# A change to a kernel

A Trainium2 kernel in Tile. Each change is traced through the code before it is run; then its result is given, and at the end why.

## The inputs

From the reference program:

~~~python
D_MODEL = 1024
BATCH = 1
SEQ = 512
DEPTH = 1
MEM_LEN = 256
MIX_WIDTH = D_MODEL
HGRN_WIDTH = MIX_WIDTH // 2
MLSTM_WIDTH = MIX_WIDTH - HGRN_WIDTH
HGRN_HEADS = 4
HGRN_HEAD_DIM = HGRN_WIDTH // HGRN_HEADS
MLSTM_HEADS = 4
MLSTM_HEAD_DIM = MLSTM_WIDTH // MLSTM_HEADS
CONV_WIDTH = 5
XATTN_HEADS = 4
XATTN_HEAD_DIM = D_MODEL // XATTN_HEADS
D_FF = 4 * D_MODEL
CHUNK = 64
NORM_EPS = 1e-6
MLSTM_FGATE_BIAS = 3.0
IN_SPLITS = (HGRN_WIDTH, HGRN_WIDTH, HGRN_WIDTH, HGRN_WIDTH, HGRN_WIDTH,
             MLSTM_WIDTH, MLSTM_WIDTH, MLSTM_WIDTH, MLSTM_WIDTH,
             MLSTM_HEADS, MLSTM_HEADS, MLSTM_HEADS, MLSTM_HEADS)
D_IN = 5 * HGRN_WIDTH + 4 * MLSTM_WIDTH + 4 * MLSTM_HEADS
kernel_name = "bidir_hgrn2_mlstm_hybrid_encoder"
_drawn_inputs = setup_inputs
def setup_inputs(seed: int = 0) -> dict:
    key = jax.random.key(seed)
    ks = jax.random.split(key, 20)
    def nrm(k, shape, scale):
        return jax.random.normal(k, shape, jnp.float32) * scale
    def gain(k, shape):
        return 1.0 + 0.05 * jax.random.normal(k, shape, jnp.float32)
    fgate_offset = jnp.concatenate([jnp.zeros((D_IN - 2 * MLSTM_HEADS,), jnp.float32),
                                    jnp.full((2 * MLSTM_HEADS,), MLSTM_FGATE_BIAS, jnp.float32)])
    return {
        "x": nrm(ks[0], (BATCH, SEQ, D_MODEL), 1.0),
        "mem": nrm(ks[1], (BATCH, MEM_LEN, D_MODEL), 1.0),
        "norm_mix": gain(ks[2], (DEPTH, D_MODEL)),
        "norm_xattn": gain(ks[3], (DEPTH, D_MODEL)),
        "norm_mem": gain(ks[4], (DEPTH, D_MODEL)),
        "norm_mlp": gain(ks[5], (DEPTH, D_MODEL)),
        "norm_final": gain(ks[6], (D_MODEL,)),
        "w_in": nrm(ks[7], (DEPTH, D_MODEL, D_IN), D_MODEL ** -0.5),
        "b_in": nrm(ks[8], (DEPTH, D_IN), 0.02) + fgate_offset,
        "hgrn_lb_logits": nrm(ks[9], (2, DEPTH, HGRN_WIDTH), 0.5),
        "hgrn_norm": gain(ks[10], (DEPTH, HGRN_WIDTH)),
        "mlstm_conv_w": nrm(ks[11], (DEPTH, CONV_WIDTH, 2 * MLSTM_WIDTH), CONV_WIDTH ** -0.5),
        "mlstm_conv_b": nrm(ks[12], (DEPTH, 2 * MLSTM_WIDTH), 0.02),
        "mlstm_norm": gain(ks[13], (DEPTH, MLSTM_WIDTH)),
        "w_out": nrm(ks[14], (DEPTH, MIX_WIDTH, D_MODEL), MIX_WIDTH ** -0.5),
        "w_xq": nrm(ks[15], (DEPTH, D_MODEL, D_MODEL), D_MODEL ** -0.5),
        "w_xkv": nrm(ks[16], (DEPTH, D_MODEL, 2 * D_MODEL), D_MODEL ** -0.5),
        "w_xo": nrm(ks[17], (DEPTH, D_MODEL, D_MODEL), D_MODEL ** -0.5),
        "w_up": nrm(ks[18], (DEPTH, D_MODEL, D_FF), D_MODEL ** -0.5),
        "w_down": nrm(ks[19], (DEPTH, D_FF, D_MODEL), D_FF ** -0.5),
    }
def setup_inputs(seed=0):
    import zlib
    import numpy as np
    out = dict(_drawn_inputs(seed))
    spreads = {}
    factors = {'norm_xattn': 8.0,
     'norm_mem': 8.0,
     'hgrn_norm': 2.713,
     'mlstm_conv_b': 8.0,
     'mlstm_norm': 3.136,
     'norm_mlp': 6.197}
    for name, (base, spread) in spreads.items():
        noise = np.random.default_rng([zlib.crc32(name.encode()), seed]).standard_normal(out[name].shape)
        drawn = base * np.exp(spread * noise) if base else spread * noise
        out[name] = __import__('jax').numpy.asarray(drawn.astype(out[name].dtype))
    for name, factor in factors.items():
        out[name] = (out[name] * factor).astype(out[name].dtype)
    return out
~~~

## The kernel

This version passes the check below. Parts that the changes do not touch are left out, as marked.

~~~python
from contextlib import ExitStack
from itertools import chain
import numpy as np
import concourse.bass as bass
import concourse.tile as tile
from concourse import mybir
from concourse._compat import with_exitstack
F32 = mybir.dt.float32
F32R = mybir.dt.float32r
U8 = mybir.dt.uint8
AF = mybir.ActivationFunctionType
ALU = mybir.AluOpType
AX = mybir.AxisListType
PSUM = bass.MemoryType.PSUM
P = 128
S = 512
D = 1024
M = 256
KT = D // P
# ... lines 20 to 34 left out
LEVELS = (1, 2, 4, 8, 16, 32, 64)
def _split_order():
# ... lines 37 to 40 left out
    seq = t("in", 0, 1536) + [("d", "gate", 0, 0)]
    for g in (0, 512, 1024, 2048):
        seq += d("in", g, 2)
    for g in (0, 512, 1024):
        seq += d("in", g + 256, 2)
    seq += d("in", 2304, 2) + d("in", 2560, 2) + d("in", 3072, 2)
    seq += t("in", 0, 3584) + d("in", 4096, 2) + d("in", 4352, 2)
    seq += d("in", 2816, 2) + d("in", 3328, 2)
    seq += d("kv", 0, 8) + t("kv", 0, 1024) + t("kv", 0, 1536)
    seq += t("out", 0, 0) + t("out", 0, 512)
    seq += d("xq", 0, 8)
    seq += t("xo", 0, 0) + t("xo", 4, 512, 2)
    for f in range(4):
        for g in range(2):
            seq += d("up", 1024 * f + 256 * g, 2) + d("up", 1024 * f + 512 + 256 * g, 2)
        seq += [("t", "down", 8 * f + 2 * g + k, 0) for g in range(2) for k in (0, 4)]
        seq += [("t", "down", 8 * f + 2 * g + 4, 512) for g in range(2)]
    seq += [("t", "down", 8 * f + 2 * g, 512) for f in range(4) for g in range(2)]
    seq += t("xo", 0, 512, 2)
    return seq
SEQ = _split_order()
SIDX = {key: i for i, key in enumerate(SEQ)}
NSTREAM = SIDX["d", "up", 0, 0]
@with_exitstack
def trunk(ctx: ExitStack, tc: tile.TileContext, x, mem, wpk, vec, cst, lmask, rmask, rows, out):
# ... lines 66 to 71 stand in the diff
    cnt = [0]
    def nm(s):
        cnt[0] += 1
        return f"{s}_{cnt[0]}"
    def T(tag, w, bufs, dt=F32):
        return (sb if w == 516 else big).tile([P, w], dt, tag=tag, name=nm(tag), bufs=bufs)
    def mmb():
        return psm.tile([P, 512], F32, tag="mm", name=nm("mm"))
    def smb():
        return pss.tile([P, 512], F32, tag="sm", name=nm("sm"))
    def tiny(w):
        return sb.tile([P, w], F32, tag=f"tiny{w}", name=nm("tiny"), bufs=2 if w == 8 else 6)
    def ap(t, off, *dims):
        a = t[:, :]
        return bass.AP(a.tensor, a.offset + off, [list(a.ap[0])] + [list(d) for d in dims])
    A16 = lambda: T("as", 2624, 2)
    A4 = lambda dt=F32: T("a4", 1024, 10, dt)
    T2 = lambda: T("t2", 516, 5)
    G4 = lambda dt=F32: T("gate", 1024, 2, dt)
    RG = lambda: T("rg", 1024, 1)
    VV = lambda: T("vv", 516, 8)
    XT = lambda: [T("xT", 4096, 2, F32R) for _ in range(2)]
    YT1 = lambda dt=F32R: T("yT", 1024, 8, dt)
# ... lines 95 to 102 stand in the diff
    xfull = [xin[t // 2][:, (t % 2) * 1280:(t % 2) * 1280 + 1025] for t in range(4)]
    xtile = [z[:, 0:1024] for z in xfull]
    misc = sb.tile([P, 64], F32, name="misc")
    nh = misc[:, 0:1]
    nh0 = misc[:, 1:2]
    ones = T2()
    gp.memset(ones[:, 0:P], 1.0)
    gp.memset(nh0, -0.5)
    for t in range(4):
        gp.memset(xfull[t][:, 1024:1025], float(np.sqrt(EPS * D)))
    nh_made = sc.activation(nh, nh0, AF.Copy)
    def behind(a, b):
        tc.add_manual_dep(a.ins, b.ins.name, mybir.DependencyInfo(mybir.DependencyClass.NoSync, mybir.DependencyReason.DATA),
                          reason="order of an engine")
# ... lines 117 to 120 left out
    behind(nc.scalar.dma_start(out=cs, in_=cst[:, 0:NC1]), row_load)
# ... lines 122 to 125 left out
    def keep_busy(n):
        for _ in range(n):
# ... lines 128 to 130 left out
    with tc.manual_schedule(engines={mybir.EngineType.PE}):
        keep_busy(6)
        spread(0)
        keep_busy(4)
    def small_setup():
# ... lines 136 to 145 stand in the diff
        sc.activation(le, le, AF.Exp)
        v.reciprocal(lr, le)
        v.tensor_tensor(out=le, in0=le, in1=lr, op=ALU.mult)
        v.tensor_tensor(out=lb[:, 0:8], in0=le, in1=le, op=ALU.subtract)
        v.tensor_scalar(out=lb[:, 8:16], in0=lb[:, 0:8], scalar1=-1.0, scalar2=1.0, op0=ALU.mult, op1=ALU.add)
# ... lines 151 to 153 left out
    selr = sb.tile([P, 8], F32R, name="selr")
    lb = misc[:, 10:26]
    negb = misc[:, 2:10]
    def rstd_of(ss, w, n):
# ... lines 158 to 160 left out
        gp.tensor_tensor(out=r, in0=ms, in1=nh.to_broadcast([P, w]), op=ALU.pow)
# ... lines 162 to 165 left out
    def tick():
        for _ in range(rate[0]):
            tick1()
    def tick1():
        if chains:
            turn[0] += 1
            g = chains[turn[0] % min(2, len(chains))]
            try:
                next(g)
# ... lines 175 to 183 left out
    def load(i):
        if i >= NSTREAM or i in st_tiles:
            return
        t = T("st", 1024, 3)
        nc.sync.dma_start(out=t, in_=wpk[i])
        st_tiles[i] = t
    def split(i):
# ... lines 191 to 194 left out
        hi, lo = T("wh", 1024, 3, F32R), T("wl", 1024, 3, F32R)
        made = split_out(hi, lo, s)
        hl_tiles[i] = (hi, lo)
        return made[1]
    def weights(key):
        i = SIDX[key]
        with (tc.high_priority() if i > 2 else ExitStack()):
# ... lines 202 to 208 stand in the diff
        pe.matmul(ps, lhsT=ah, rhs=bh, start=first, stop=False)
        pe.matmul(ps, lhsT=ah, rhs=bl, start=False, stop=False)
        pe.matmul(ps, lhsT=al, rhs=bh, start=False, stop=last)
    def xk(tiles, n=512):
        o = []
        for k in range(8):
            t = tiles[k // 4]
            b = (k % 4) * 2 * n
            o.append((t[:, b:b + n], t[:, b + n:b + 2 * n]))
        return o
    def proj_d(mat, c0, xs, n=512, count=2):
        for j in range(count):
# ... lines 221 to 227 left out
            yield ps
            tick()
    def proj_t(mat, k0, c0, xs, ntile=4, pre=None, late=False):
        acc = [mmb() for _ in range(ntile)]
        def part(t, q, w):
            for k in range(2):
                kk = 2 * q + k
                xh, xl = xs[kk][0][:, t * P:t * P + P], xs[kk][1][:, t * P:t * P + P]
                z = slice(k * 512, k * 512 + 512)
                mm3(acc[t], xh, xl, w[0][:, z], w[1][:, z], kk == 0, kk == 7)
        for q in range(2 if late else 3):
            w = weights(("t", mat, k0 + 2 * q, c0))
            for t in range(ntile):
                part(t, q, w)
                if t % 2 == 1:
                    tick()
        if pre is not None:
            pre()
        tail = [(q, weights(("t", mat, k0 + 2 * q, c0))) for q in range(2 if late else 3, 4)]
        for t in range(ntile):
            for q, w in tail:
                part(t, q, w)
            yield t, acc[t]
# ... lines 251 to 263 left out
    def x_stat(t):
        ss = tiny(1)
        if t == 0:
            s0, s1 = tiny(1), tiny(1)
            sc.activation(junk[:, 512:1025], xfull[t][:, 512:1025], AF.Square, scale=1.0 / 32, accum_out=s1)
            xg = xfull[t][:, 0:512]
            v.scalar_tensor_tensor(out=junk0[:, 0:512], in0=xg, scalar=1.0 / D, in1=xg, op0=ALU.mult, op1=ALU.mult, accum_out=s0)
            v.tensor_tensor(out=ss, in0=s0, in1=s1, op=ALU.add)
# ... lines 272 to 274 left out
        gp.tensor_tensor(out=rx[t], in0=ss, in1=nh, op=ALU.pow)
# ... lines 276 to 282 left out
    def x_split(t, g):
        p3 = tp[t, g][:, :].rearrange("p (k t) -> p k t", t=P)
        split_out(ap(xT[g], t * P, [1024, 4], [1, P]), ap(xT[g], 512 + t * P, [1024, 4], [1, P]), p3)
    acc_v = [mmb() for _ in range(4)]
# ... lines 287 to 341 left out
    def bias_row(i):
        b = T2()
        nc.sync.dma_start(out=b[:, 0:512], in_=rows[1 + i // 2:2 + i // 2, (i % 2) * 512:(i % 2) * 512 + 512].to_broadcast([P, 512]))
# ... lines 345 to 348 left out
    for t, ps in enumerate(acc_v):
# ... lines 350 to 352 left out
        vh.append(d)
    ys = [None] * 8
    def hgrn_evac(p, which, psums, st):
        for j, ps in psums:
            h = 2 * p + j
            if which == 0:
                sg = T2()
                bq = vc[:, V_Q + h:V_Q + h + 1]
                sc.activation(sg[:, 0:512], ps, AF.Sigmoid, bias=bq)
                qt = T2()
                v.scalar_tensor_tensor(out=qt[:, 0:512], in0=ps, scalar=bq, in1=sg[:, 0:512], op0=ALU.add, op1=ALU.mult)
                st[h] = {"q": qt}
            else:
                dr = which - 1
                s_ = st[h]
# ... lines 368 to 375 left out
                oml, lbc = lb[:, 8 + c:9 + c], lb[:, c:c + 1]
                v.tensor_scalar(out=sg, in0=sg, scalar1=oml, scalar2=lbc, op0=ALU.mult, op1=ALU.add)
                v.tensor_scalar(out=kk, in0=kk, scalar1=oml, scalar2=None, op0=ALU.mult)
    def hgrn_pair(p):
# ... lines 380 to 402 stand in the diff
                                tc.add_manual_dep(mm.ins, o.ins.name,
                                                  mybir.DependencyInfo(mybir.DependencyClass.NoSync, mybir.DependencyReason.DATA),
                                                  reason="both heads together")
        def kcomb(j, L):
            return sc.activation(kc[j].rearrange("p (b e j) -> p b e j", e=2, j=L),
# ... lines 408 to 439 stand in the diff
                for c in range(3):
# ... lines 441 to 448 stand in the diff
                ps = smb()
                for c in range(3):
                    z = slice(c * P, c * P + P)
                    pe.matmul(ps[:, z], lhsT=kT[j][dr][:, z], rhs=vh[dr + c][:, h * P:h * P + P], start=True, stop=True)
                c = 2 * dr
                sc.activation(St[j][dr][:, c * P:c * P + P], ps[:, c * P:c * P + P], AF.Copy)
                for n in range(2):
                    o, c = c, c + (-1 if dr else 1)
                    z = dr * 640 + c * P
                    v.scalar_tensor_tensor(out=St[j][dr][:, c * P:c * P + P], in0=St[j][dr][:, o * P:o * P + P], scalar=f[j][:, z:z + 1],
                                           in1=ps[:, c * P:c * P + P], op0=ALU.mult, op1=ALU.add)
            yield
        outs = []
        for j, h in enumerate(hs):
            ps = smb()
            for t in range(4):
                z = slice(t * P, t * P + P)
                terms = [(A[j][:, z], vh[t][:, h * P:h * P + P])]
                if t > 0:
                    terms.append((q2[j][:, 512 + t * P:640 + t * P], St[j][0][:, t * P - P:t * P]))
                if t < 3:
                    terms.append((q2[j][:, z], St[j][1][:, z]))
                for n, (a, b) in enumerate(terms):
                    pe.matmul(ps[:, z], lhsT=a, rhs=b, start=n == 0, stop=n == len(terms) - 1)
            o = T2()
            sc.activation(o[:, 0:512], ps, AF.Copy)
            outs.append(head_out(o, hst[h]["gate"], V_HN + h, h))
            next(outs[j])
            if j == 1:
                scored.add(p)
            yield
        for g in outs:
            yield from g
    def update(q2, k, f, L):
        nb = 512 // (2 * L)
        qa = ap(q2, 0, [512 + L, 2], [2 * L, nb], [1, L])
        ta = ap(f, 512 + L, [-(512 + L), 2], [2 * L, nb], [0, L])
        op = v.tensor_tensor(out=qa, in0=qa, in1=ta, op=ALU.mult)
        ka = ap(k, 0, [512 + L, 2], [2 * L, nb], [1, L])
        tb = ap(f, L, [512 - L, 2], [2 * L, nb], [0, L])
        v.tensor_tensor(out=ka, in0=ka, in1=tb, op=ALU.mult)
        fa = ap(f, 0, [512, 2], [2 * L, nb])
        fb = ap(f, L, [512, 2], [2 * L, nb])
        v.tensor_tensor(out=fa, in0=fa, in1=fb, op=ALU.mult)
        return [op]
    def head_out(o, gate, gcol, idx):
        junk = T2()
# ... lines 496 to 499 left out
        r, _ = rstd_of(ss, 4, P)
        v.tensor_tensor(out=o[:, 0:512].rearrange("p (t e) -> p t e", e=P),
                        in0=o[:, 0:512].rearrange("p (t e) -> p t e", e=P),
                        in1=r.unsqueeze(2).to_broadcast([P, 4, P]), op=ALU.mult)
        yield
        ps = smb()
# ... lines 506 to 510 left out
        split_out(ys[idx][0], ys[idx][1], gate)
        yield
# ... lines 513 to 516 left out
        ps = mmb()
# ... lines 518 to 524 left out
    def gates_chain():
        grow = ml["grow"]
        ps = smb()
        for t in range(4):
            pe.transpose(ps[:, t * P:t * P + P], grow[:, t * P:t * P + P], ident)
        gt = sb.tile([P, 64], F32, name="gt")
# ... lines 531 to 550 left out
        for _ in range(4):
            yield
# ... lines 553 to 555 left out
        for i, c in enumerate((C_INC, C_SUF, C_ISUF, C_PRE, C_ONE)):
            pe.matmul(pb[:, i * 32:i * 32 + 32], lhsT=tri[:, c:c + P], rhs=lf, start=True, stop=True)
        bd = sb.tile([P, 128], F32, name="bd")
# ... lines 559 to 562 left out
        for dr in range(2):
            v.tensor_tensor(out=bg(0, dr), in0=igd(dr), in1=pg(2 * dr, dr), op=ALU.subtract)
            v.tensor_tensor(out=bg(1, dr), in0=igd(dr), in1=pg(2 * dr + 1, dr), op=ALU.add)
        for dr in range(2):
# ... lines 567 to 569 left out
        yield
        lp = A4()
        gp.memset(lp[:, 0:512], 0.0)
        for dr in range(2):
            v.tensor_copy(ap(lp, dr * 32, [P, 4], [1, 4]), ap(lf, dr * 4, [8, 4], [1, 4]))
            v.tensor_copy(ap(lp, 64 + dr * 32, [P, 4], [1, 4]), igd(dr))
        ps = smb()
# ... lines 577 to 579 left out
        sc.activation(lrow[0:64, 0:512], ps[0:64, :], AF.Copy)
        sc.activation(grow[0:64, 0:512], ps[64:128, :], AF.Copy)
        rm = lp[:, 512:1024]
        nc.sync.dma_start(out=rm[0:64, 0:512], in_=rmask)
        yield
        fm = A4()
        Fr, mr = fm[:, 0:512], fm[:, 512:1024]
        gp.memset(Fr[0:64, 0:512], 0.0)
        gp.memset(mr[0:64, 0:512], 0.0)
        def rows_ap(t, dr):
# ... lines 590 to 592 left out
            return bass.AP(a.tensor, a.offset + 511, [list(a.ap[0]), [-1, 512]])
        for dr in range(2):
            v.tensor_tensor_scan(out=rows_ap(mr, dr), data0=rows_ap(lrow, dr), data1=rows_ap(grow, dr),
                                 initial=0.0, op0=ALU.add, op1=ALU.max)
        yield
        for dr in range(2):
            v.tensor_tensor_scan(out=rows_ap(Fr, dr), data0=rows_ap(rm, dr), data1=rows_ap(lrow, dr),
                                 initial=0.0, op0=ALU.mult, op1=ALU.add)
        yield
        ps = smb()
        for t in range(4):
            pe.transpose(ps[:, t * 64:t * 64 + 64], mr[0:64, t * P:t * P + P], ident[0:64, 0:64])
        em = sb.tile([P, 32], F32, name="em")
        sc.activation(em[:, :].rearrange("p (w g h) -> p w g h", g=2, h=4), ap(ps, 0, [64, 4], [32, 2], [1, 4]), AF.Exp, scale=-1.0)
        ml["em"] = em
        mc = sb.tile([P, 32], F32, name="mc")
        sc.activation(mc[:, :].rearrange("p (w g h) -> p w g h", g=2, h=4), ap(ps, 0, [64, 4], [32, 2], [1, 4]), AF.Copy)
        pm = smb()
        for dr in range(2):
# ... lines 612 to 616 left out
        for dr in range(2):
# ... lines 618 to 634 left out
        for t, ps in proj_t("in", 0, 3584, xs):
# ... lines 636 to 659 left out
    def mlstm_chain(h, gate):
        q, k = mq[h][:, 0:512], mq[h][:, 512:1024]
        St = A16()
# ... lines 663 to 665 left out
        kw = lambda dr: St[:, 1032 + dr * 388:1032 + dr * 388 + 384]
        cst_ = lambda c, dr: St[:, 1032 + dr * 388 + c * 129:1032 + dr * 388 + c * 129 + 129]
        for dr in range(2):
# ... lines 669 to 686 left out
        ps = smb()
# ... lines 688 to 690 left out
        for dr in range(2):
# ... lines 692 to 694 left out
        for dr in range(2):
# ... lines 696 to 698 left out
        for dr in range(2):
# ... lines 700 to 702 left out
        for dr in range(2):
# ... lines 704 to 744 left out
        for j, ps in enumerate(proj_d("in", c0, xs)):
# ... lines 746 to 782 left out
    for t in range(2):
# ... lines 784 to 791 left out
        r, _ = rstd_of(ss, 1, D)
# ... lines 793 to 798 left out
    for k in range(8):
        ps = smb()
# ... lines 801 to 803 left out
        hi, lo = ms[k]
# ... lines 805 to 808 left out
    kT = [A4(F32R) for _ in range(4)]
    for i in range(4):
        for j, ps in enumerate(proj_d("kv", 256 * i, ms, 256)):
            split_out(kT[i][:, j * 512:j * 512 + 256], kT[i][:, j * 512 + 256:j * 512 + 512], ps[:, :256])
    mvx = {}
    for c in range(2):
        for t, ps in proj_t("kv", 0, 1024 + 512 * c, ms, 2):
            d = A4(F32R)
            split_out(d[:, 0:512], d[:, 512:1024], ps)
# ... lines 818 to 827 left out
    def stats(ssum, t, c):
        junk = T2()
        return sc.activation(junk[:, 0:512], xr[t, c], AF.Square, accum_out=ssum[:, 2 * t + c:2 * t + c + 1])
    def proj_res(mat, k0, src, tgt, st, pre=None, late=False):
        for c in range(2):
            for t, ps in proj_t(mat, k0, 512 * c, src, pre=pre if c == 0 else None, late=late and c == 0):
                v.tensor_tensor(out=xr[t, c], in0=ps, in1=xr[t, c], op=ALU.add)
                stats(st, t, c)
                transp(tgt, t, c)
    def transp(tgt, t, c):
        dst, gcol = tgt
        ps = smb()
        for k in range(4):
            pe.transpose(ps[:, k * P:k * P + P], xr[t, c][:, k * P:k * P + P], ident)
        for k in range(4):
            g = vc[:, gcol + 4 * c + k:gcol + 4 * c + k + 1]
            hi = dst[c][:, k * 1024 + t * P:k * 1024 + t * P + P]
            lo = dst[c][:, k * 1024 + 512 + t * P:k * 1024 + 512 + t * P + P]
            sc.activation(hi, ps[:, k * P:k * P + P], AF.Copy, scale=g)
            v.scalar_tensor_tensor(out=lo, in0=ps[:, k * P:k * P + P], scalar=g, in1=hi.bitcast(F32), op0=ALU.mult, op1=ALU.subtract)
    def rstd_tok(st, n=1.0):
        s4 = tiny(4)
        v.tensor_tensor(out=s4[:, :].unsqueeze(2), in0=ap(st, 0, [2, 4], [1, 1]), in1=ap(st, 1, [2, 4], [1, 1]), op=ALU.add)
        ms_ = tiny(4)
        v.tensor_scalar(out=ms_, in0=s4, scalar1=1.0 / D, scalar2=EPS, op0=ALU.mult, op1=ALU.add)
# ... lines 853 to 859 left out
    gp.tensor_tensor(out=esc[:, 0:4], in0=ms1, in1=nh.to_broadcast([P, 4]), op=ALU.pow)
# ... lines 861 to 864 left out
    def xattn_chain(h):
        sp = [smb(), smb()]
        for t in range(4):
            ps = sp[t // 2][:, (t % 2) * 256:(t % 2) * 256 + 256]
            for j in range(2):
                qh, ql = qd[h][j][:, t * P:t * P + P], qd[h][j][:, 512 + t * P:512 + t * P + P]
                kh, kl = kT[h][:, j * 512:j * 512 + 256], kT[h][:, j * 512 + 256:j * 512 + 512]
                mm3(ps, qh, ql, kh, kl, j == 0, j == 1)
        mx, sm, rs = tiny(4), tiny(4), tiny(4)
        prs = []
        for u in range(2):
            v.tensor_reduce(out=mx[:, 2 * u:2 * u + 2], in_=sp[u][:, :].rearrange("p (t k) -> p t k", k=256), op=ALU.max, axis=AX.X)
            v.tensor_tensor(out=mx[:, 2 * u:2 * u + 2], in0=mx[:, 2 * u:2 * u + 2], in1=esc[:, 4 + 2 * u:6 + 2 * u], op=ALU.mult)
            pr = T2()
# ... lines 879 to 886 left out
            prs.append(pr)
        yield
# ... lines 889 to 894 left out
        for j in range(2):
            split_out(pT[:, j * 1024:j * 1024 + 512], pT[:, j * 1024 + 512:j * 1024 + 1024], pp[j])
        yield
        for j in range(2):
# ... lines 899 to 905 left out
            split_out(d[:, 0:512], d[:, 512:1024], ps)
# ... lines 907 to 910 left out
            sa = T2()[:, 0:512]
            if h < 2:
# ... lines 913 to 915 left out
                sc.activation(o, ps, AF.Copy)
                v.tensor_tensor(out=sa[:, 0:256], in0=o[:, 0:256], in1=o[:, 256:512], op=ALU.subtract)
                split_out(y1, z1, sa[:, 0:256])
                sta_o[2 * h + j]["P7"] = (y1, z1)
# ... lines 920 to 924 left out
            s4 = T2()[:, 0:256]
# ... lines 926 to 928 left out
            split_out(ya[:, 0:512], ya[:, 512:1024], sa)
            split_out(y1, z1, s4)
            e["P5"], e["P6"] = [(ya[:, u:u + 256], ya[:, 512 + u:768 + u]) for u in (0, 256)]
            e["P3"] = (y1, z1)
            for u, nme in enumerate(("P2", "P4")):
                e[nme] = (d[:, u * 256:u * 256 + 256], d[:, 512 + u * 256:768 + u * 256])
    of, one = {}, {}
    sta_o = [{} for _ in range(4)]
    JOBS = [(p, g) for p in ("P1", "P7", "P2", "P5", "P6", "P3", "P4") for g in range(2)]
    jobs_hl, sums, q_made = {}, {}, [None]
    def block(f, g, kh, c):
        return SIDX["t", "down" if f >= 0 else "xo", max(f, 0) * 8 + 2 * g + 4 * kh, 512 * c]
    def sum_loads(nme):
        if nme == "T3":
            t2 = [G4()[:, :] for _ in range(2)]
        else:
            t = A16()
            t2 = [t[:, g * 1024:g * 1024 + 1024] for g in range(2)]
        for i, b in enumerate(((0, 1), (1, 1)) if nme == "T3" else ((0, 1), (0, 0))):
            for g in range(2):
                sums[nme, g] = t2[g]
                add_block(t2[g], block(-1, g, *b), i > 0)
    def add_block(dst, idx, accumulate=True):
        kw = dict(accum_op=ALU.add) if accumulate else {}
        return gp.dma_start(out=dst, in_=wpk[idx], **kw)
    PLAIN = {"P1": (0, 0), "P2": (1, 0), "P3": (1, 1)}
    SUMS = {"P6": "T3", "P5": "U", "P7": "T3", "P4": "T3"}
    def job(n):
# ... lines 957 to 959 left out
        if p in PLAIN:
            i = block(-1, g, *PLAIN[p])
            split(i)
            return hl_tiles[i]
        if n not in jobs_hl:
            s_ = sums[SUMS[p], g]
            hi, lo = T("wh", 1024, 3, F32R), T("wl", 1024, 3, F32R)
            made = split_out(hi, lo, s_)
            if n == 2:
                for a, b in zip(made, q_made[0]):
                    behind(a, b)
            jobs_hl[n] = (hi, lo)
            if p == "P7":
                add_block(s_, block(-1, g, 0, 0))
            if p == "P6":
                add_block(s_, block(-1, g, 1, 0))
        return jobs_hl[n]
# ... lines 977 to 1036 stand in the diff
    INTO = {True: INTO, False: {**INTO, "P6": [(2, 1, -1), (0, 1, -1)], "P7": [(2, 1, -1), (2, 0, 1)]}}
    LAST = {True: {("P2", 0, 0), ("P3", 0, 1), ("P4", 2, 0), ("P7", 2, 1)}, False: {("P2", 0, 0), ("P3", 0, 1), ("P4", 2, 0), ("P6", 2, 1)}}
    def by_blocks(st, sta, banks, done, ready=None, after=None):
        mlp = st >= 0
        user = {"P1": 0, "P2": 1, "P5": 2, "P6": 0, "P3": 2, "P7": 0 if mlp else 3, "P4": 0}
        opens = {"P1", "P2", "P5"} if mlp else {"P1", "P2", "P5", "P7"}
        jobs = MORDER[st] if mlp else JOBS
        held = {}
        def product(p, g, u, w, first, end):
            for k in range(2):
# ... lines 1047 to 1049 left out
                fl = dict(skip_group_check=True)
# ... lines 1051 to 1054 left out
            if after is not None:
                after()
        def ahead(n):
            if mlp:
                return mahead(len(JOBS) * st + n)
            with tc.high_priority():
                for m in range(n, n + 3):
                    job(m)
                i = max(hl_tiles)
                for m in range(i + 1, i + 4):
                    load(m)
# ... lines 1066 to 1074 stand in the diff
                done(t0 + u, c, held[user[p]][u], sign, (p, t0, c) in LAST[mlp])
        n = 0
        while n < len(jobs):
            p, g = jobs[n]
            if ready is not None:
# ... lines 1080 to 1082 left out
            if p == "P4":
# ... lines 1084 to 1097 left out
    for h in range(4):
# ... lines 1099 to 1101 left out
        for ps in proj_d("xq", 256 * h, x2):
            d = YT1()
            q_made[0] = split_out(d[:, 0:512], d[:, 512:1024], ps)
            qd[h].append(d)
        chains.append(xattn_chain(h))
    st2 = misc[:, 34:42]
    x3T = XT()
    def heads_in(p, g):
        if (p, g) in (("P1", 1), ("P7", 1), ("P2", 0)):
# ... lines 1111 to 1113 left out
        if (p, g) == ("P5", 0):
            drain()
    later = []
    def after_product():
        for w in list(later):
# ... lines 1119 to 1122 left out
    fx, rt, sraw = {}, {}, [None]
    def add_out(t, c, ps, sign, last):
# ... lines 1125 to 1132 left out
        if (t, c) == (2, 0):
            turn_x2[0] = [smb(), smb()]
            later.append([1, lambda: flip(turn_x2[0], (2,), 0)])
        elif (t, c) == (3, 0):
            later.append([0, lambda: flip(turn_x2[0], (3,), 0)])
            later.append([1, lambda: norm_half(1)])
        elif t % 2:
            later.append([0 if (t, c) == (1, 1) else 3, lambda: flip([smb(), smb()], (t - 1, t), c)])
            if (t, c) == (1, 1):
                later.append([1, lambda: norm_half(0)])
    turn_x2 = [None]
    def flip(banks, ts, c):
        for i, ps in enumerate(banks):
# ... lines 1146 to 1153 left out
        with (tc.high_priority() if (t, c) == (3, 0) else ExitStack()):
            for kk in range(4):
                sc.activation(fx[t // 2, c][:, kk * 256:kk * 256 + 256], banks[kk // 2][:, (kk % 2) * 256:(kk % 2) * 256 + 256], AF.Copy,
# ... lines 1157 to 1162 left out
    def rstd_half(u):
        s2_, m2_ = tiny(2), tiny(2)
        a = ap(st2, 4 * u, [2, 2], [1, 1])
        b = ap(st2, 4 * u + 1, [2, 2], [1, 1])
# ... lines 1167 to 1177 stand in the diff
        v.tensor_tensor(out=z.rearrange("p (k t) -> p k t", t=256), in0=z.rearrange("p (k t) -> p k t", t=256),
                        in1=r.unsqueeze(1).to_broadcast([P, 2, 256]), op=ALU.mult)
    def part_split(p, x, h):
        z = slice(h * 512, h * 512 + 512)
        split_out(xf[p][0][:, z], xf[p][1][:, z], x[:, z])
    def norm_half(u):
        ps = smb()
        for t in range(2):
            pe.transpose(ps[:, t * P:t * P + P], rt[u][:, t:t + 1].to_broadcast([P, P]), ident)
        with tc.high_priority():
            sc.activation(rrow[:, u * 256:u * 256 + 256], ps[:, 0:256], AF.Copy)
            for p, x in ((("P1", fx[0, 0]), ("P2", fx[0, 1])) if u == 0 else (("P5", sraw[0]),)):
# ... lines 1190 to 1198 left out
        split_out(*xf["P3"], x3_)
        split_out(*xf["P6"], d)
# ... lines 1201 to 1203 left out
        split_out(*xf["P7"], x1)
        for h in range(2):
            times_r(x4, 1, h)
        split_out(*xf["P4"], x4)
    for p in range(4):
        sta_o[p]["P1"] = tuple(t[:, 0:256] for t in os_[p])
    ctx.enter_context(tc.manual_schedule(engines={mybir.EngineType.PE}))
    xf = {}
    for i, p in enumerate(("P1", "P2", "P5", "P4")):
        xf[p] = [x3T[i // 2][:, (i % 2) * 2048 + z:(i % 2) * 2048 + z + 1024] for z in (0, 1024)]
    for p in ("P3", "P6", "P7"):
# ... lines 1215 to 1220 stand in the diff
        (nc.scalar if t == 3 else nc.sync).dma_start(out=out[t * P:t * P + P, first * 512:first * 512 + 512], in_=xr[t, first])
        z = xr[t, o]
        ends[t][0] = v.scalar_tensor_tensor(out=z, in0=z, scalar=r, in1=gfin[:, o * 512:o * 512 + 512], op0=ALU.mult, op1=ALU.mult)
        nc.sync.dma_start(out=out[t * P:t * P + P, o * 512:o * 512 + 512], in_=z)
    st3 = misc[:, 42:50]
    pieces, half, ends, s_last = {}, {}, {}, [None]
    def add_to(t, c, ps, sign, fin=False):
# ... lines 1228 to 1232 left out
        if t == 3 and t in pieces:
            behind(s_last[0], added)
            behind(ends[2][1], squared)
        if t not in pieces:
            pieces[t] = c
            half[t] = tiny(1)
            v.tensor_scalar(out=half[t], in0=st3[:, 2 * t + c:2 * t + c + 1], scalar1=1.0 / D, scalar2=EPS, op0=ALU.mult, op1=ALU.add)
# ... lines 1240 to 1242 left out
        s_last[0] = v.tensor_scalar(out=s1, in0=st3[:, 2 * t + c:2 * t + c + 1], scalar1=1.0 / D, scalar2=half[t], op0=ALU.mult, op1=ALU.add)
        if t == 3:
            behind(ends[2][0], s_last[0])
        gp.tensor_tensor(out=r, in0=s1, in1=nh, op=ALU.pow)
        finish(t, r, pieces[t])
    gfin = None
    def up(st):
        A, B, C, y, forms = {}, {}, {}, {}, {}
        fl = dict(skip_group_check=True)
        def square(t, src):
            sc.activation(t, src, AF.Relu)
            sc.activation(t, t, AF.Square)
        def form(p, g, src, buf):
            t = buf(F32R)
            split_out(t[:, 0:512], t[:, 512:1024], src)
            forms[p, g] = t
        def first(g):
            v.tensor_tensor(out=y[3, g], in0=y[2, g], in1=y[3, g], op=ALU.subtract)
            form("P5", g, y[3, g], A4)
        def second(g):
            v.tensor_tensor(out=y[3, g], in0=y[3, g], in1=y[0, g], op=ALU.subtract)
            form("P6", g, y[3, g], A4)
# ... lines 1265 to 1267 left out
        def fourth(g):
            v.tensor_tensor(out=y[0, g], in0=y[0, g], in1=y[2, g], op=ALU.subtract)
            form("P7", g, y[0, g], A4)
        yt = lambda dt: YT1(dt)
        for n, (p, g) in enumerate(MORDER[st]):
            hi, lo = mahead(len(JOBS) * st + n)
            if p == "P1":
                A[g] = smb()
            if p == "P2":
                B[g] = mmb()
            if p == "P5":
                C[g] = mmb()
            ps = B[g] if p == "P2" else C[g] if p in ("P5", "P3") else A[g]
            xh, xl = xf[p]
            for k in range(2):
                o = ps[:, k * 256:k * 256 + 256]
                for kt in range(4):
                    z = slice(k * 512 + kt * P, k * 512 + kt * P + P)
                    m = slice(kt * 256, kt * 256 + 256)
                    new = k == kt == 0 and p in ("P1", "P2", "P5")
                    pe.matmul(o, lhsT=hi[:, z], rhs=xh[:, m], start=new, stop=False, **fl)
                    pe.matmul(o, lhsT=hi[:, z], rhs=xl[:, m], start=False, stop=False, **fl)
                    pe.matmul(o, lhsT=lo[:, z], rhs=xh[:, m], start=False, stop=kt == 3, **fl)
                after_product()
            if p == "P1":
                y[0, g] = msum[g][:, 2048:2560]
                sc.activation(y[0, g], ps, AF.Copy)
# ... lines 1295 to 1298 left out
            elif p == "P5":
                y[3, g] = T2()[:, 0:512]
                sc.activation(y[3, g], ps, AF.Copy)
            elif p == "P6":
                y[1, g] = rrow[:, (1 - g) * 512:(1 - g) * 512 + 512]
                sc.activation(y[1, g], ps, AF.Copy)
            if p in ("P3", "P6") and {("P3", g), ("P6", g)} <= set(MORDER[st][:n + 1]):
# ... lines 1306 to 1309 left out
            if p == "P7":
                v.tensor_tensor(out=y[3, g], in0=y[3, g], in1=ps, op=ALU.subtract)
                square(y[3, g], y[3, g])
                form("P4", g, y[3, g], A4)
            elif p == "P4":
                y[2, g] = T2()[:, 0:512]
# ... lines 1316 to 1321 left out
        sta = [{} for _ in range(4)]
# ... lines 1323 to 1327 left out
        def ready(p, g):
            for at, fn in ((("P5", 0), second), (("P2", 0), third), (("P6", 0), fourth)):
# ... lines 1330 to 1335 left out
    for f in range(4):
        sta, ready = up(2 * f)
        if f == 3:
            gfin = RG()
            nc.sync.dma_start(out=gfin, in_=rows[3:4, :].to_broadcast([P, D]))
        by_blocks(2 * f + 1, sta, (sm2, mm2, sm2), lambda t, c, ps, sign, last: add_to(t, c, ps, sign, f == 3 and last), ready)
def _consts():
# ... lines 1343 to 1355 left out
    lmask = np.zeros((P, len(LEVELS) * P), np.float32)
    for n, L in enumerate(LEVELS):
        lmask[:, n * P:n * P + P] = (tau // (2 * L) == s // (2 * L)) & (tau // L != s // L)
# ... lines 1359 to 1362 left out
def kernel(**inputs):
# ... lines 1364 to 1368 left out
    mats = {"in": g["w_in"][0], "kv": g["w_xkv"][0], "out": g["w_out"][0], "xq": g["w_xq"][0],
            "xo": g["w_xo"][0], "up": g["w_up"][0], "down": g["w_down"][0]}
    b_in = g["b_in"][0]
    wg = np.zeros((D, P), f32)
# ... lines 1373 to 1377 left out
    wpk = np.empty((len(SEQ), P, 1024), f32)
    for i, (kind, m, k0, c0) in enumerate(SEQ):
        W = mats[m]
        if kind == "d":
            wpk[i] = W[:, c0:c0 + P].reshape(8, P, P).transpose(1, 0, 2).reshape(P, 1024)
        else:
            wpk[i] = W[k0 * P:k0 * P + 256, c0:c0 + 512].reshape(2, P, 512).transpose(1, 0, 2).reshape(P, 1024)
# ... lines 1385 to 1412 left out
    for name, a in (("x", x), ("mem", mem), ("wpk", wpk), ("vec", vec), ("cst", cst),
# ... lines 1414 to 1416 left out
        args.append(nc.dram_tensor(f"in_{name}", a.shape, mybir.dt.from_np(a.dtype), kind="ExternalInput").ap())
# ... lines 1418 to 1422 left out
~~~

## The check

Each version is built for the chip and then run in the instruction-level simulator with its race detector on. The run must end, and the outputs must be finite and agree with the reference within bounds. A version can fail by a data race, a semaphore race, a deadlock, NaN or inf, wrong values, a read of memory that it has not written, or a refusal by the build. The simulator fills memory that was never written with NaN and refuses most reads of bytes that still belong to an earlier tile. Tile gives a tile its slot at its first write; tiles of one tag take their slots in the order in which the code first writes them, while other ready work may be reordered; a deadlock over slots is found when the kernel is built.

## Change 1, to the kernel above

~~~diff
--- before.py
+++ after.py
@@ -66,6 +66,7 @@
     nc = tc.nc
     big = ctx.enter_context(tc.tile_pool(name="big", bufs=1))
     sb = ctx.enter_context(tc.tile_pool(name="sb", bufs=1))
+    hbm = ctx.enter_context(tc.tile_pool(name="hbm", bufs=1, space=bass.MemoryType.DRAM))
     psm = ctx.enter_context(tc.tile_pool(name="psm", bufs=4, space=PSUM))
     pss = ctx.enter_context(tc.tile_pool(name="pss", bufs=4, space=PSUM))
     v, sc, gp, pe = nc.vector, nc.scalar, nc.gpsimd, nc.tensor
@@ -95,8 +96,8 @@
     hl = lambda t: (t[:, 0:512], t[:, 512:1024])
     cs = sb.tile([P, NC1], F32, name="cs")
     vc = sb.tile([P, NV], F32, name="vc")
-    NLV = len(LEVELS) - 1
-    lm = sb.tile([P, NLV * 64], U8, name="lm")
+    NLV = len(LEVELS) - 2
+    lm = sb.tile([P, NLV * 32], U8, name="lm")
     ident = cs[:, C_ID:C_ID + P]
     grow1 = RG()
     xin = [A16(), A16()]
@@ -136,10 +137,10 @@
         lmf = A4()
         nc.sync.dma_start(out=vc, in_=vec)
         nc.sync.dma_start(out=lmf[:, 0:len(LEVELS) * P], in_=lmask)
-        for j in range(2):
-            a = lmf[64 * j:64 * j + 64, 64 * j:NLV * P]
-            v.tensor_copy(lm[64 * j:64 * j + 64, :].rearrange("p (l t) -> p l t", t=64),
-                          bass.AP(a.tensor, a.offset, [list(a.ap[0]), [P, NLV], [1, 64]]))
+        for j in range(4):
+            a = lmf[32 * j:32 * j + 32, 32 * j:NLV * P]
+            v.tensor_copy(lm[32 * j:32 * j + 32, :].rearrange("p (l t) -> p l t", t=32),
+                          bass.AP(a.tensor, a.offset, [list(a.ap[0]), [P, NLV], [1, 32]]))
         le, lr = tiny(8), tiny(8)
         lg = vc[:, V_LB:V_LB + 8]
         v.tensor_tensor(out=le, in0=lg, in1=lg, op=ALU.subtract)
@@ -202,7 +203,45 @@
             for n in range(i, i + 3):
                 split(n)
             load(i + 3)
+        for _ in range(0 if i < 4 else 1 + i % 2):
+            next(form_steps, None)
         return hl_tiles[i]
+    mforms = {}
+    def mblock(st, g, kh, c):
+        f = st // 2
+        if st % 2:
+            return wpk[SIDX["t", "down", f * 8 + 2 * g + 4 * kh, 512 * c]]
+        i = SIDX["d", "up", 0, 1024 * f + 512 * c + 256 * g]
+        return wpk[i:i + 2, :, kh * 512:kh * 512 + 512].rearrange("n p c -> p n c")
+    def mfill(eng, dst, st, g, b, accumulate=False):
+        kw = dict(accum_op=ALU.add) if accumulate else {}
+        if st % 2 == 0:
+            dst = dst.rearrange("p (n c) -> p n c", n=2)
+        return eng.dma_start(out=dst, in_=mblock(st, g, *b), max_dma_last_dim=4096, **kw)
+    def make_forms():
+        def steps(st):
+            f = {}
+            for g in range(2):
+                for p in ("P5", "P7", "P6", "P4"):
+                    f[p, g] = mforms[st, p, g] = hbm.tile([P, 1024], F32, tag=f"f{st}{p}{g}", name=f"form_{st}_{p}_{g}")
+            for g in range(2):
+                for p in ("P5", "P7"):
+                    yield lambda: mfill(nc.sync, f[p, g][:, :], st, g, (0, 1))
+            for g in range(2):
+                yield lambda: mfill(gp, f["P5", g][:, :], st, g, (0, 0), True)
+                yield lambda: mfill(gp, f["P7", g][:, :], st, g, (1, 1), True)
+            for src, dst, b in (("P7", "P6", (0, 0)), ("P6", "P4", (1, 0))):
+                for g in range(2):
+                    yield lambda: nc.sync.dma_start(out=f[dst, g][:, :], in_=f[src, g][:, :], max_dma_last_dim=4096)
+                for g in range(2):
+                    yield lambda: mfill(gp, f[dst, g][:, :], st, g, b, True)
+        for s0 in range(0, 8, 2):
+            for a, b in zip(steps(s0), steps(s0 + 1)):
+                a()
+                yield 1
+                b()
+                yield 1
+    form_steps = make_forms()
     def split_out(dst_hi, dst_lo, src):
         return sc.activation(dst_hi, src, AF.Copy), v.tensor_tensor(out=dst_lo, in0=src, in1=dst_hi.bitcast(F32), op=ALU.subtract)
     def mm3(ps, ah, al, bh, bl, first, last):
@@ -380,23 +419,24 @@
         hs = (2 * p, 2 * p + 1)
         q, f, k = [[hst[h][n] for h in hs] for n in ("q", "f", "k")]
         q2 = [A4(), A4()]
-        A = [A16(), A16()]
-        D = A[0][:, 2048:2560]
-        kc = [A[1][:, 2048:2560], T2()[:, 0:512]]
+        w0, w1 = A16(), A16()
+        A = [w0[:, 0:512], w0[:, 512:1024]]
+        D = w1[:, 2048:2304]
+        kc = [w1[:, 1536:2048], T2()[:, 0:512]]
         ready = [None, None]
         for j in range(2):
             v.tensor_tensor(out=q2[j][:, 0:512], in0=q[j][:, 0:512], in1=f[j][:, 512:1024], op=ALU.mult)
             v.tensor_tensor(out=q2[j][:, 512:1024], in0=q[j][:, 0:512], in1=f[j][:, 0:512], op=ALU.mult)
             v.tensor_tensor(out=kc[j], in0=k[j][:, 0:512], in1=k[j][:, 512:1024], op=ALU.add)
-        def part(t, off, step, i):
-            a = t[64 * i:64 * i + 64, off:off + 64]
-            return bass.AP(a.tensor, a.offset, [list(a.ap[0]), [step, 4], [1, 64]])
-        def scores(ps, rhs):
+        def part(t, off, step, i, b):
+            a = t[b * i:b * i + b, off:off + b]
+            return bass.AP(a.tensor, a.offset, [list(a.ap[0]), [step, 8], [1, b]])
+        def scores(ps, rhs, b=32):
             for j in range(2):
                 for w in range(4):
-                    for i in range(2):
-                        z = j * 256 + w * 64
-                        mm = pe.matmul(ps[64 * i:64 * i + 64, z:z + 64], lhsT=kc[j][:, w * P + 64 * i:w * P + 64 * i + 64],
+                    for i in range(P // b):
+                        z = (j * 4 + w) * b
+                        mm = pe.matmul(ps[b * i:b * i + b, z:z + b], lhsT=kc[j][:, w * P + b * i:w * P + b * i + b],
                                        rhs=rhs(j, w * P, i), start=True, stop=True)
                         if ready[1] is not None and j == w == i == 0:
                             for o in ready[1]:
@@ -408,32 +448,33 @@
                                  ap(k[j], 0, [2 * L, 512 // (2 * L)], [512 + L, 2], [1, L]), AF.Copy)
         yield
         ps = smb()
-        scores(ps, lambda j, o, i: q[j][:, o + 64 * i:o + 64 * i + 64])
-        sc.activation(D, ps, AF.Copy)
+        scores(ps, lambda j, o, i: q[j][:, o + 32 * i:o + 32 * i + 32])
+        sc.activation(D, ps[:, 0:256], AF.Copy)
         for j in range(2):
             ready[j] = [kcomb(j, 1)]
         yield
         for li, L in enumerate(LEVELS):
             ps = smb()
-            if L < 64:
-                scores(ps, lambda j, o, i: ap(q2[j], o + 64 * i, [2 * L, 64 // (2 * L)], [512 + L, 2], [1, L]))
+            if L < 32:
+                scores(ps, lambda j, o, i: ap(q2[j], o + 32 * i, [2 * L, 32 // (2 * L)], [512 + L, 2], [1, L]))
             else:
-                scores(ps, lambda j, o, i: q2[j][:, o + (1 - i) * 576:o + (1 - i) * 576 + 64])
+                scores(ps, lambda j, o, i: q2[j][:, o + (i ^ 1) * L + (512 if i % 2 == 0 else 0):o + (i ^ 1) * L + (512 if i % 2 == 0 else 0) + L], L)
             for j in range(2):
                 ready[j] = update(q2[j], k[j], f[j], L)
                 if L < 64:
                     ready[j].append(kcomb(j, 2 * L))
-            if L < 64:
-                v.copy_predicated(D.rearrange("p (w t) -> p w t", t=64), lm[:, li * 64:li * 64 + 64].unsqueeze(1).to_broadcast([P, 8, 64]),
-                                  ps[:, :].rearrange("p (w t) -> p w t", t=64))
+            if L < 32:
+                v.copy_predicated(D.rearrange("p (w t) -> p w t", t=32), lm[:, li * 32:li * 32 + 32].unsqueeze(1).to_broadcast([P, 8, 32]),
+                                  ps[:, 0:256].rearrange("p (w t) -> p w t", t=32))
             else:
-                for j in range(2):
-                    for i in range(2):
-                        sc.activation(part(A[j], 64 * (1 - i), P, i), part(ps, j * 256, 64, i), AF.Copy)
+                for i in range(P // L):
+                    sc.activation(part(w0, L * (i ^ 1), P, i, L), part(ps, 0, L, i, L), AF.Copy)
             for _ in range(pace[0]):
                 yield
-        kT = [[A[j][:, 512 + dr * 384:896 + dr * 384] for dr in range(2)] for j in range(2)]
-        St = [[A[j][:, 1280 + dr * 384:1664 + dr * 384] for dr in range(2)] for j in range(2)]
+        kT = [[z[:, o + dr * 384:o + 384 + dr * 384] for dr in range(2)] for z, o in ((w0, 1024), (w1, 0))]
+        St = [[z[:, o + dr * 384:o + 384 + dr * 384] for dr in range(2)] for z, o in ((w0, 1792), (w1, 768))]
+        for i in range(4):
+            sc.activation(part(w0, 32 * i, P, i, 32), part(D, 0, 32, i, 32), AF.Copy)
         for j in range(2):
             for dr in range(2):
                 ps = smb()
@@ -441,8 +482,6 @@
                     z = dr * 640 + c * P
                     pe.transpose(ps[:, c * P:c * P + P], k[j][:, z:z + P], ident)
                 sc.activation(kT[j][dr], ps[:, 0:384], AF.Copy)
-            for i in range(2):
-                sc.activation(part(A[j], 64 * i, P, i), part(D, j * 256, 64, i), AF.Copy)
             yield
         for j, h in enumerate(hs):
             for dr in range(2):
@@ -977,60 +1016,34 @@
     two = lambda *ps: [(p, g) for p in ps for g in range(2)]
     seq = lambda s: [("P" + w[0], "ab".index(w[1])) for w in s.split()]
     MORDER = [seq("1a 2a 1b 2b 5a 5b 3a 6a 3b 7a 6b 4a 7b 4b")] + [two("P1", "P5", "P2", "P6", "P3", "P7", "P4"),
-              seq("1a 2a 5a 3a 5b 1b 6a 2b 7a 6b 4a 3b 7b 4b")] * 4
+              seq("1a 2a 5a 1b 3a 5b 6a 2b 7a 6b 4a 3b 7b 4b")] * 4
     MJ = [(st, p, g) for st in range(8) for p, g in MORDER[st]]
     mst, mhl, msum = {}, {}, []
-    def mblock(st, g, kh, c):
-        f = st // 2
-        if st % 2:
-            return wpk[block(f, g, kh, c)]
-        i = SIDX["d", "up", 0, 1024 * f + 512 * c + 256 * g]
-        return wpk[i:i + 2, :, kh * 512:kh * 512 + 512].rearrange("n p c -> p n c")
-    def mfill(eng, dst, st, g, b, accumulate=False):
-        kw = dict(accum_op=ALU.add) if accumulate else {}
-        if st % 2 == 0:
-            dst = dst.rearrange("p (n c) -> p n c", n=2)
-        return eng.dma_start(out=dst, in_=mblock(st, g, *b), **kw)
-    def chain_buf(st, g):
-        return msum[st % 2][:, g * 1024:g * 1024 + 1024]
-    def pair_buf(st, g):
-        return chain_buf(st + 1, g)
-    def sum_start(st, pair, gs, after=None):
-        if st < 8:
-            for i, b in enumerate(((0, 1), (1, 1) if pair else (0, 0))):
-                for g in gs:
-                    o = mfill(gp, (pair_buf if pair else chain_buf)(st, g), st, g, b, i > 0)
-                    if after is not None:
-                        behind(o, after)
     def mload(n):
-        if n < len(MJ) and n not in mst and MJ[n][1] in PLAIN:
+        if n < len(MJ) and n not in mst:
             st, p, g = MJ[n]
             mst[n] = T("st", 1024, 3)
-            mfill(nc.sync, mst[n][:, :], st, g, PLAIN[p])
+            if p in PLAIN:
+                mfill(nc.sync, mst[n][:, :], st, g, PLAIN[p])
+            else:
+                nc.sync.dma_start(out=mst[n], in_=mforms[st, p, g][:, :], max_dma_last_dim=4096)
     def msplit(n):
         if n >= len(MJ):
             return
         if n not in mhl:
-            st, p, g = MJ[n]
             mload(n)
-            src = mst[n][:, :] if p in PLAIN else (pair_buf if p == "P7" else chain_buf)(st, g)
             hi, lo = T("wh", 1024, 3, F32R), T("wl", 1024, 3, F32R)
-            split_out(hi, lo, src)
+            split_out(hi, lo, mst[n])
             mhl[n] = (hi, lo)
-            if p == "P5":
-                adds.append(mfill(gp, src, st, g, (1, 1), True))
-            if p == "P6":
-                mfill(gp, src, st, g, (1, 0), True)
-            if p in ("P7", "P4"):
-                sum_start(st + 1, p == "P4", (g,))
         return mhl[n]
-    adds = []
     def mahead(n):
         with tc.high_priority():
             for m in range(n, n + 3):
                 msplit(m)
             for m in range(n + 3, n + 7):
                 mload(m)
+        if n % 3 == 0:
+            next(form_steps, None)
         return mhl[n]
     INTO = {"P1": [(0, 0, 1)], "P2": [(0, 0, 1)], "P5": [(2, 1, 1)], "P6": [(0, 1, -1)], "P3": [(0, 1, 1)], "P7": [(2, 1, -1)],
             "P4": [(2, 0, 1)]}
@@ -1066,9 +1079,6 @@
                 for m in range(n + 3 - len(JOBS), n + 7 - len(JOBS)):
                     if m >= 0:
                         mload(m)
-            if n == 5:
-                msum.extend([A16(), A16()])
-                sum_start(0, False, (0, 1))
             return job(n)
         def finished(p, u):
             for t0, c, sign in INTO[mlp][p]:
@@ -1167,11 +1177,7 @@
         v.tensor_tensor(out=s2_[:, :].unsqueeze(2), in0=a, in1=b, op=ALU.add)
         v.tensor_scalar(out=m2_, in0=s2_, scalar1=1.0 / D, scalar2=EPS, op0=ALU.mult, op1=ALU.add)
         rt[u] = tiny(2)
-        pw = gp.tensor_tensor(out=rt[u], in0=m2_, in1=nh.to_broadcast([P, 2]), op=ALU.pow)
-        for a in adds:
-            behind(a, pw)
-        if u == 1:
-            sum_start(0, True, (0, 1), pw)
+        gp.tensor_tensor(out=rt[u], in0=m2_, in1=nh.to_broadcast([P, 2]), op=ALU.pow)
     def times_r(x, u, h):
         z = x[:, h * 512:h * 512 + 512]
         r = rrow[:, u * 256:u * 256 + 256]
@@ -1215,6 +1221,7 @@
         xf[p] = [YT1()[:, :], YT1()[:, :]]
     rrow = RG()
     by_blocks(-1, sta_o, (mm2, mm2, sm2, sm2), add_out, heads_in, after_product)
+    msum.extend([A16(), A16()])
     def finish(t, r, first):
         o = 1 - first
         ends[t] = [None, sc.activation(xr[t, first], xr[t, first], AF.Copy, scale=r)]
~~~

### Trace

1. Hunks in order.
 - Pool `hbm` in DRAM, bufs=1.
 - `NLV` goes from 6 to 5 and `lm` becomes [128,160] U8.
 - The mask copy runs over four 32-row blocks.
 - `weights` advances a generator `form_steps`. `mblock` and `mfill` are moved up, and a new `make_forms` writes DRAM tiles `f{st}{p}{g}`.
 - `hgrn_pair`: `w0`, `w1` (tag "as"), new places for A, D and kc, and 32-wide score blocks in "sm" banks.
 - Levels: L<32 by mask, L=32 and 64 by block. kT and St move, and the final D copy moves.
 - MLP: `mload` reads every form through tag "st", and `msplit` splits from it. The chain and pair sums are removed.
 - `MORDER`, the place of `msum`, and the `behind` edges on `pw` change.

2. Mask copy. For j=3, `a = lmf[96:128, 96:640]`, steps [128,5],[1,32]. The last index is 96+4*128+31=639, inside. The destination is 5*32=160 columns, the width of `lm`. `lmf` is loaded whole first (896 columns). Levels 1, 2, 4, 8, 16 are read as li 0 to 4, ending at column 160. Closed.

3. Does `scores` stay inside bank and quadrant? With b=32, i is 0..3 and the output is `ps[32i:32i+32, z:z+32]`, z=(4j+w)*32, at most 224+32=256. Output starts 0, 32, 64, 96 are legal column tiles by the Trainium skill's TensorE page. Each has `start=True` and nothing accumulates, so cleared bits harm nothing (PSUM page). For L=64, b=64 and z reaches 512, one bank. Closed.

4. Is the rhs right? For L=16 the pattern is [32,1],[528,2],[1,16]: the first 16 columns come from the backward half, and the next 16 from 512+16 on. For L=32, i=0 takes o+32+512, i=1 takes o, i=2 takes o+96+512, i=3 takes o+64. Even key blocks pair with the later query block in the forward half, odd ones with the earlier block in the backward half. At L=64, i=0 gives o+576 and i=1 gives o, equal to the old `(1 - i) * 576`. Closed by values.

5. Is every byte of A written before it is read? Row block i gets own columns 32i from D, sibling columns 32(i^1) at L=32, and the other 64 columns at L=64. That is 32+32+64=128 per window. `part` has 8 windows of step 128 on `w0`, covering 0 to 1023, so both heads. The D source is step 32, 8 windows, 256 columns. The D copy is emitted before the output matmuls. Complete.

6. Do the places overlap? w0: A 0:1024, kT[0] 1024:1792, St[0] 1792:2560. w1: kT[1] 0:768, St[1] 768:1536, kc[0] 1536:2048, D 2048:2304. The width is 2624. No overlap. D is in `w1` and the copy goes to `w0`, so there is no self-overlap either.

7. Slots of "as". Previously both tiles were first written near the start of a pair (kc[0], then D). Now `w1` is written at kc[0], while `w0` is first written at the L=32 evacuation. Could another chain take the second slot between them and never give it up? `mlstm_chain` shows one `A16()`: it could run to its end and release, and the pair would then continue. Two pairs interleaved, each holding its `w1` and wanting its `w0`, would be a cycle. `scored.add(p)` is set exactly after the last score reads of a pair, which points to an ordering of users, but the lines that read `scored` and that append the chains are left out. No printed line shows two pairs both in this window. The risk stays as a residue.

8. Generator closures. Do the lambdas see a later `g` or `dst`? `zip` advances both generators and then `a()` and `b()` run before either resumes, so each paused frame holds its own current values. Each `steps` has 4+4+8=16 yields, so a pair gives 32 and all four give 128.

9. Are the values the old sums? P5 = (0,1)+(0,0). P7 = (0,1)+(1,1). P6 = P7+(0,0), the old chain after P5. P4 = P6+(1,0). All match. Each DRAM tile has a plain fill or copy before its accumulate. The skill's DMA page says accumulates need the earlier DMA's completion and that queues give no order. These are Tile tiles with tracked accesses, so the sync fill, the gp add and the sync copy are chained by semaphores. Accumulates are issued on gpsimd, as that page requires; the plain ones go on sync.

10. Are the fills emitted before the loads that read them? SEQ indices up to xq end at 68, and the first six xo blocks take 69 to 74. `weights` for i=4..68 gives 65+32=97 steps (96 if one is off), so stages 0 to 5 are complete before the MLP. Stages 6 and 7 need steps 97 to 128. `mahead` at n=0,3,...,90 adds 31. Stage 6's P5a (n=86) is loaded at `mahead(80)`; it needs step 105, and 27 calls have given 123 or more. P4a (n=94), loaded at `mahead(88)`, needs 125; 30 calls give 126 or more. P4b (n=97), loaded at `mahead(91)`, needs 127; 31 calls give 127 or more. Stage 7's P4 forms load after that and need 126 and 128: `mahead(93)` gives at least 128, and n=110 loads at 104. The first stage's P5a (n=4) is loaded near the end of the xo products, long after its steps. In time.

11. Tag "st", 3 slots. `mahead(n)` writes code for loads n+3 to n+6 while split n+3 comes one call later. Is that a cycle? Load n+6 waits for split n+3. That split needs `wh`/`wl` of n, released by the products of n, which do not need load n+6. First writes follow n. The xo blocks up to 74 are loaded by job 8, when the first `mload(0)` appears. No cycle.

12. `msum` is now taken after `by_blocks(-1)`. Its shown use is `msum[g][:, 2048:2560]`, written by `sc.activation` before reading. The earlier "as" user U is read by P5 jobs already emitted. The removed `behind` edges were NoSync order only and no data rested on them. `rt[u]` is still written by `gp` pow.

13. Legality: the DRAM copies touch no PSUM. The vector copy and the scalar evacuations start at partitions 0, 32, 64, 96. `copy_predicated` operands are all [128,8,32]. The up case views dst as [p,2,512] against the same source shape. SBUF falls, with `lm` smaller.

14. Weighing: the riskiest new access is the `mload` read of stage 6's P4 form at n=97, closed by the step count in 10 and the tracked DRAM tile. The residue is the late first write of `w0`, which would be a slot deadlock if two pairs interleave in unprinted code. The printed lines point to a pass.

Verdict before the run: it passes the check (chance of passing: 75 in 100).

### Result

The version passed the check. It also gave the right result on a Trainium2 chip.

## Why change 1 passed

A near version produced NaN or inf:

~~~text
NonfiniteError: form_6_P6_0_6990 has 131072 nan elements, 100%
~~~

From that version to this one:

~~~diff
--- before.py
+++ after.py
@@ -204,5 +204,5 @@
                 split(n)
             load(i + 3)
-        if i > 3:
+        for _ in range(0 if i < 4 else 1 + i % 2):
             next(form_steps, None)
         return hl_tiles[i]
@@ -1043,5 +1043,5 @@
             for m in range(n + 3, n + 7):
                 mload(m)
-        if n % 2:
+        if n % 3 == 0:
             next(form_steps, None)
         return mhl[n]
~~~

The forms in DRAM are written only as fast as `form_steps` is advanced, and a load emitted before its write has no write to wait for. All stages take 128 steps. Stage 6 owns the odd steps from 97, so its P6, g=0 copy is step 113 and its add step 117. P6, g=0 is n=90, and `mload(90)` is emitted in `mahead(84)`.

In the near version, `if i > 3` gives 65 steps for i = 4 to 68, and `if n % 2` gives 42 more before that load. At 107 of the 113 steps needed, the tile is wholly unwritten. That matches the message: `form_6_P6_0` has 131072 NaN elements (128 x 1024), 100%.

Here `1 + i % 2` gives 33 + 64 = 97, and `n % 3 == 0` adds 28 before `mahead(84)`: 125, past 117. The tightest load is P4, g=1 (n=97, in `mahead(91)`): 97 + 31 = 128 against 127.

By this count the `weights` line is the cure; the `n % 3` line alone advances less often than the old one. The split of the two edits is not run. The rule comes from the code and the message.

The trace in hindsight. The forecast was right. Step 10 decided it: it counted generator steps against emitted loads, and its needs of 105, 125, 127, 126 and 128 recount correctly, as do 123, 126 and 127 given with one `weights` call off. It did not work P6, g=0, the form the message names; that needs 117 and has at least 124. By the same count the near version also loaded P5, g=1 (n=89, in `mahead(83)`) at step 106, after its fill (101) but before its add (109), which gives a partial sum and no NaN; here it has at least 124. Step 7 rested on left-out lines about how chains are admitted; the pass settles its doubt over the late first write of `w0`, since a slot deadlock would have stopped the build. Step 10's 96 or 97 also allows for a `weights` call whose line is not printed.

To carry over. When buffers are filled by a generator that other calls advance, count the steps emitted before each load, for the latest stage and its last forms, and compare them with the step that completes that buffer.
